# A change to a kernel

A Trainium2 kernel in raw Bass for eight cores. Each change is traced through the code before it is run; then its result is given, and at the end why.

## The inputs

From the reference program:

~~~python
D_MODEL = 4096
BATCH = 1
SEQ = 8192
DEPTH = 1
PLE_DIM = 256
HEAD_DIM = 64
ATTN_WIDTH = D_MODEL // 2
N_Q_HEADS = ATTN_WIDTH // HEAD_DIM
GQA_GROUP = 8
N_KV_HEADS = N_Q_HEADS // GQA_GROUP
KV_WIDTH = N_KV_HEADS * HEAD_DIM
WINDOW = 128
BLOCK = 128
POOL_WINDOWS = (2, 4, 8, 16)
N_POOL_GROUPS = 4
POOL_WIDTH = D_MODEL // 2
POOL_GROUP_DIM = POOL_WIDTH // N_POOL_GROUPS
IN_WIDTH = ATTN_WIDTH + 2 * KV_WIDTH + POOL_WIDTH + 2 * D_MODEL
D_FF = 11008
CONV_WIDTH = 3
RMS_EPS = 1e-6
MASK_VALUE = -1e30
kernel_name = "hybrid_swa_sink_pool_convffn_ple"
def setup_inputs(seed: int = 0) -> dict:
    key = jax.random.key(seed)
    ks = jax.random.split(key, 24)
    f32 = jnp.float32
    def w(k, shape, fan_in):
        return jax.random.normal(k, shape, f32) * (fan_in ** -0.5)
    def gain(k, n):
        return 1.0 + 0.05 * jax.random.normal(k, (DEPTH, n), f32)
    return {
        "x": jax.random.normal(ks[0], (BATCH, SEQ, D_MODEL), f32),
        "p": jax.random.normal(ks[1], (DEPTH, BATCH, SEQ, PLE_DIM), f32),
        "norm_mix_pre": gain(ks[2], D_MODEL),
        "w_in": w(ks[3], (DEPTH, D_MODEL, IN_WIDTH), D_MODEL),
        "attn_sinks": jax.random.normal(ks[4], (DEPTH, N_Q_HEADS), f32),
        "w_pool": w(ks[5], (DEPTH, N_POOL_GROUPS, POOL_GROUP_DIM, POOL_GROUP_DIM), POOL_GROUP_DIM),
        "pool_scale": 1.0 + 0.1 * jax.random.normal(ks[6], (DEPTH, POOL_WIDTH), f32),
        "w_branch_attn": w(ks[7], (DEPTH, ATTN_WIDTH, D_MODEL), ATTN_WIDTH),
        "w_branch_pool": w(ks[8], (DEPTH, POOL_WIDTH, D_MODEL), POOL_WIDTH),
        "w_out": w(ks[9], (DEPTH, D_MODEL, D_MODEL), D_MODEL),
        "norm_mix_post": gain(ks[10], D_MODEL),
        "norm_ffn_pre": gain(ks[11], D_MODEL),
        "w_up": w(ks[12], (DEPTH, D_MODEL, 2 * D_FF), D_MODEL),
        "conv_w": w(ks[13], (DEPTH, CONV_WIDTH, 2 * D_FF), CONV_WIDTH),
        "conv_b": 0.01 * jax.random.normal(ks[14], (DEPTH, 2 * D_FF), f32),
        "w_down": w(ks[15], (DEPTH, D_FF, D_MODEL), D_FF),
        "norm_ffn_post": gain(ks[16], D_MODEL),
        "norm_ple_gate": gain(ks[17], D_MODEL),
        "w_ple_gate": w(ks[18], (DEPTH, D_MODEL, D_MODEL), D_MODEL),
        "w_ple": w(ks[19], (DEPTH, PLE_DIM, D_MODEL), PLE_DIM),
        "norm_ple_post": gain(ks[20], D_MODEL),
    }
~~~

## The kernel

This version passes the check below. Parts that the changes do not touch are left out, as marked.

~~~python
import numpy as np
from contextlib import ExitStack
import concourse.bass as bass
import concourse.mybir as mybir
from concourse.bass_utils import run_bass_kernel_spmd
F32 = mybir.dt.float32
BF16 = mybir.dt.bfloat16
AF = mybir.ActivationFunctionType
ALU = mybir.AluOpType
D = 4096
NCH = 32
DFF = 11008
NFF = 86
TOK = 1024
NE = 1026
# ... lines 16 to 19 left out
EO = HALO - 2
# ... lines 21 to 26 left out
EPS = 1e-6
# ... lines 28 to 36 stand in the diff
def kf(ks, f):
# ... lines 38 to 44 left out
def plans():
# ... lines 46 to 59 left out
    dn = [[(k, 2 * g + j) for k in do for j in (0, 1)] for g in range(16)]
# ... lines 61 to 67 left out
def nblocks(name):
    return BLOCKS.get(name, 8)
def slab_table():
    seq, at, pos = [], {}, {}
# ... lines 72 to 74 left out
        pos[name] = p0 + n
# ... lines 76 to 110 left out
def GATE_ORDER(f):
    return ("ga", "ya", "gp", "yp") if f > 0 else ("ga", "gp", "ya", "yp")
def bank_table():
# ... lines 114 to 138 left out
    for j in range(NFF):
        put(("up", j, 0))
        put(("up", j, 1))
    out["total"] = tuple(n)
    return out
SLABS, AT = slab_table()
GRP = bank_table()
def end_of(key):
    n = {"k": 4, "u": 4, "pw": 2, "q": 4, "ga": 4, "gp": 4, "ya": 2, "yp": 2, "pg": 4, "pl": 1, "dn": 22, "up": 8,
         "o": 4}[key[0]]
    if key in (("o", 0), ("o", 1)):
        return AT[("o", 0)] + 8
# ... lines 151 to 180 stand in the diff
    if stage == "q" and f >= 1:
        return [5 * (f - 1) + j for j in slot_of(i)]
    if stage == "ga" and f == 0:
        return [75 + j for j in slot_of(i)] + ([80] if i == 3 else [])
    return []
def down_slab(g, pos):
    return AT[("dn", g)] + pos // 4
def build_nc():
    nc = bass.Bass("TRN2", target_bir_lowering=False)
    P = plans()
    uo, do = up_order(), down_order()
    def din(name, shape, dt=F32):
        return nc.dram_tensor(name, list(shape), dt, kind="ExternalInput").ap()
    def dscr(name, shape, dt=F32):
        return nc.dram_tensor(name, list(shape), dt, kind="Internal").ap()
    xT = din("xT", [NCH, 128, NH])
    pT_in = din("pT", [2, 128, TOK])
    wd = {n: din(n, [len(b) // nblocks(n), 128, 128 * nblocks(n)]) for n, b in P.items()}
    wv_d = din("wv", [8, 128, 1024])
# ... lines 200 to 207 left out
    out_d = nc.dram_tensor("out", [NCH, 128, TOK], F32, kind="ExternalOutput").ap()
# ... lines 209 to 213 left out
    a_d = dscr("a_scr", [NFF, 128, TOK], BF16)
    st = ExitStack()
    with st:
        def sb(name, shape, dt):
            return st.enter_context(nc.sbuf_tensor("sb_" + name, list(shape), dt))
        def sem(name):
            return st.enter_context(nc.semaphore("s_" + name))
# ... lines 221 to 227 stand in the diff
        pscale = sb("pscale", [128, 16], F32)
        esink = sb("esink", [128, 16], F32)
        invc = sb("invc", [128, 4, 18], F32)
        mask = sb("mask", [128, 2, 512], BF16)
        maskt = sb("maskt", [128, 4], BF16)
        ones_b = sb("ones_b", [128, 128], BF16)
        ones_f = sb("ones_f", [128, 128], F32)
        ones64 = sb("ones64", [128, 64], BF16)
        epst = sb("epst", [128, 1], F32)
        rstd_b = sb("rstd_b", [128, NH], F32)
# ... lines 238 to 249 left out
        SL = NE * 4
# ... lines 251 to 253 left out
        O_PO = O_AT + 16 * SZ_E
# ... lines 255 to 264 left out
        SGA = [av(O_SG, NE, F32), av(O_T, NE, F32)]
        SGP = [av(O_SG + 4104, NE, F32), av(O_T + 4104, NE, F32)]
# ... lines 267 to 269 left out
        wvt = avs(O_PO, 8, 1024, BF16)
# ... lines 271 to 274 left out
        O_S = NCH * SZ_E
        r1s = avs(O_S, 2, NE, F32)
        sqc = avs(O_S + 2 * SL, 2, NE, F32)
        accs = av(O_S + 4 * SL, NE, F32)
# ... lines 279 to 282 left out
        O_AH = NRES * 2048
        ah = avs(0, NRES, TOK, BF16)
# ... lines 285 to 290 left out
        sqe = avs(O_AH + 24576, 2, TOK, F32)
        acce = av(O_AH + 32768, TOK, F32)
        h2 = avs(0, NCH, TOK, BF16)
        O_F = 65536
# ... lines 295 to 299 left out
        sqf = avs(O_F + 13 * 4096, 2, TOK, F32)
        accf = av(O_F + 15 * 4096, TOK, F32)
# ... lines 302 to 314 stand in the diff
        s_rst = sems("r_out", 2)
        s_ao = sems("a_out", 2)
        s_ring = sems("ring_in", 8)
        s_pe = sem("slab_used")
        s_pesq = sem("squares_summed")
        s_pev = sem("v_summed")
# ... lines 321 to 327 stand in the diff
        s_v = sem("v_act")
        s_exp = sem("exp_act")
        s_den = sem("den_act")
        s_sig = sem("sigmoid_act")
        s_rcopy = sem("r_copy_act")
# ... lines 333 to 339 stand in the diff
        s_kd = sem("kd_dve")
        s_mx = sem("mx_dve")
        s_msk = sem("mask_dve")
        s_at = sem("at_dve")
        s_mgd = sem("merged_dve")
        s_x = sem("x_dve")
        s_conv_done = sem("conv_dve")
# ... lines 347 to 362 stand in the diff
        def bank3(key):
# ... lines 364 to 382 left out
        def pair_done(e, key):
            q, n = PAIR[key]
            e.wait_ge(s_pair[q], n)
        stream = [(g, k) for g in range(16) for k in range(NRES, NFF)]
        a_stored = {}
        for n, i in enumerate(j for j in uo if not NDIR <= j < NRES):
# ... lines 389 to 392 left out
        def up_index(i):
# ... lines 394 to 400 stand in the diff
                if n > 1:
# ... lines 402 to 408 left out
            def chunk(s0, ns, b0, npc, pw, rhs, before=None):
                for i in range(ns):
# ... lines 411 to 419 left out
                    mm.then_inc(s_pe, 1)
# ... lines 421 to 449 left out
            def values(n):
# ... lines 451 to 459 left out
                if n == 4:
                    t.wait_ge(s_free[1], GRP[("pw", 15)][1])
# ... lines 462 to 478 left out
            for i in range(4):
# ... lines 480 to 491 left out
                mm.then_inc(s_pe, 1)
# ... lines 493 to 499 stand in the diff
                    t.wait_ge(s_kd, 2)
                co = 256 * (i % 2)
                m = 128 if i < 9 else 2
                for k in range(NCH):
                    mm = t.matmul(out=ps[0:m, b, co:co + 256], lhsT=h0[k][:, T0 + 128 * i:T0 + 128 * i + m],
                                  rhs=wvt[k // 4][:, (k % 4) * 256:(k % 4 + 1) * 256], start=(k == 0),
# ... lines 506 to 508 left out
            def pool_maps(gi):
                t.wait_ge(s_mx, 4 * gi + 4)
# ... lines 511 to 513 left out
                for j in range(4):
# ... lines 515 to 524 left out
                    if j % 2:
                        mm.then_inc(s_pe, 1)
# ... lines 527 to 566 left out
            for i in range(8):
                w = slab(AT[("o", 0)] + i)
                for q in range(8):
                    k, f = 4 * i + q // 2, q % 2
                    if f == 0:
                        if k < 30:
                            t.wait_ge(s_land[k], 16)
# ... lines 574 to 578 left out
                mm.then_inc(s_pe, 1)
# ... lines 580 to 583 left out
            t.wait_ge(s_acc, 31)
# ... lines 585 to 593 left out
            for i in range(8):
                w = slab(AT[("up", 0)] + i)
                for q in range(8):
# ... lines 597 to 602 left out
                    if q == 7:
                        mm.then_inc(s_pe, 1)
# ... lines 605 to 616 left out
            for g in range(16):
# ... lines 618 to 621 left out
                for pos, k in enumerate(do):
                    if pos % 4 == 0:
                        w = slab(down_slab(g, pos))
# ... lines 625 to 628 left out
                    else:
# ... lines 630 to 636 stand in the diff
                        if pos == 0:
                            bd[j] = take_pair(("d", 2 * g + j))
                        q = 2 * (pos % 4) + j
                        for h in range(2):
                            mm = t.matmul(out=ps[:, bd[j] + h, :], lhsT=w[:, q * 128:(q + 1) * 128],
                                          rhs=a[:, h * 512:(h + 1) * 512], start=(pos == 0), stop=(pos == NFF - 1))
                    if pos % 4 == 3 or pos == NFF - 1:
                        mm.then_inc(s_pe, 1)
            t.wait_ge(s_acc, 62)
            pair_done(t, ("d", 28))
# ... lines 647 to 653 left out
            for i in range(12):
                w = slab(AT[("pg", 0)] + i)
                for q in range(8):
# ... lines 657 to 662 left out
                    if q == 7:
                        mm.then_inc(s_pe, 1)
                    if f == 2:
# ... lines 666 to 668 left out
                                          start=(k == 0), stop=(k == 31))
# ... lines 670 to 676 stand in the diff
                for k in range(2):
                    q = 2 * f + k
                    for h in range(2):
                        mm = t.matmul(out=ps[:, b0 + h, :], lhsT=w[:, q * 128:(q + 1) * 128],
                                      rhs=pTt[k][:, h * 512:(h + 1) * 512], start=(k == 0), stop=(k == 1))
                mm.then_inc(s_pe if f == 2 else s_pepl, 1)
            for f in range(3, 32):
                b0 = take_pair(("g", f))
                run(chunk(AT[("pg", f)], 4, b0, 2, 512, lambda k, h: h2[k][:, h * 512:(h + 1) * 512]))
                b0 = take_pair(("p", f))
                run(chunk(AT[("pl", f)], 1, b0, 2, 512, lambda k, h: pTt[k][:, h * 512:(h + 1) * 512]))
            t.wait_ge(s_acc, 93)
            pair_done(t, ("p", 31))
            pair_done(t, ("g", 31))
            pair_done(t, ("p", 30))
            pair_done(t, ("g", 30))
            for h in range(2):
# ... lines 694 to 725 stand in the diff
                        a.wait_ge(s_pesq, c - 1)
                    a.activation(out=sqh[c % 2], in_=xh[c % 4], func=AF.Square).then_inc(s_sq, 1)
            a.wait_ge(s_pe, 4)
            a.wait_ge(s_const, 4)
# ... lines 730 to 738 stand in the diff
                    a.wait_ge(s_pev, i // 2 + 1)
# ... lines 740 to 743 left out
                a.activation(out=vt[i][0:m, :], in_=ps[0:m, b, 256 * (i % 2):256 * (i % 2) + 256], func=AF.Copy,
                             scale=rstdT[0:m, i:i + 1]).then_inc(s_v, 1)
            def pool_maps(gi):
# ... lines 747 to 753 stand in the diff
                    if f == 0:
                        a.wait_ge(s_small, 32)
                    p = GRP[("pw", f)][0]
# ... lines 757 to 764 stand in the diff
                for n in att_slots(stage, f, i):
# ... lines 766 to 776 left out
                    if n < 80:
# ... lines 778 to 785 left out
                        else:
                            a.activation(out=s2(Ex), in_=ps[:, b0:b0 + 2, 0:4], func=AF.Exp,
# ... lines 788 to 794 stand in the diff
            nsig = [0]
# ... lines 796 to 802 stand in the diff
                    set_done(a, (s, f))
                    dst = (SGA if s == "ga" else SGP)[f % 2]
                    a.activation(out=dst, in_=dst, func=AF.Sigmoid).then_inc(s_sig, 1)
                if (s, f) == ("ga", 0):
                    attention("ga", 0, 3)
            for f in range(30):
                for s in GATE_ORDER(f):
                    gate(s, f)
            for s, f in (("ga", 30), ("gp", 30), ("ga", 31), ("gp", 31), ("ya", 30), ("yp", 30), ("ya", 31), ("yp", 31)):
                gate(s, f)
            def result(stage, f, src, copy, sq, acc, split, freed):
                if f >= 2 or stage:
                    a.wait_ge(s_rst[f % 2], 16 * (16 * stage + f // 2))
                a.activation(out=split(copy[f % 2]), in_=src, func=AF.Copy).then_inc(s_rcopy, 1)
                if f == 0:
                    a.activation(out=split(acc), in_=src, func=AF.Square).then_inc(freed, 1)
                    return
# ... lines 820 to 838 stand in the diff
                    if p >= 2:
# ... lines 840 to 843 left out
            sqrt(rstd_b[:, 1024:1026], ps[:, bank3(("up", 0, 0)), 400:402]).then_inc(s_sqrt, 1)
# ... lines 845 to 848 left out
                a.activation(out=gact[j % 2], in_=cv[0], func=AF.Gelu_apprx_tanh).then_inc(s_gelu, 1)
# ... lines 850 to 869 stand in the diff
                    p = (8 * i + q) // 3
                    a.wait_ge(s_x, 32 + p + 1)
                    a.activation(out=h2[p], in_=xr2[p % 9], func=AF.Copy, scale=gains[:, 4, p:p + 1]).then_inc(s_h, 1)
# ... lines 873 to 877 left out
            def sigmoid(f):
                pair_done(a, ("g", f))
                a.activation(out=SG[f % 3], in_=SG[f % 3], func=AF.Sigmoid).then_inc(s_sig, 1)
            def square3(f):
                pair_done(a, ("p", f))
                if f == 0:
                    a.activation(out=accf, in_=r3s[0], func=AF.Square).then_inc(s_rsq, 1)
                    return
                if f >= 3:
                    a.wait_ge(s_acc, 62 + f - 2)
# ... lines 888 to 935 stand in the diff
                                    op0=ALU.mult).then_inc(s_h0, 1)
# ... lines 937 to 939 left out
            def kd_chunk(f, b0):
                v.wait_ge(s_pe, 4 * f + 4)
                for hf in range(2):
                    j, p0 = 2 * f + hf, 64 * hf
                    v.memset(ap=kd[j][:, NH:KW], constant=0.0)
# ... lines 945 to 959 stand in the diff
                                op=ALU.mult).then_inc(s_free[GRP[("u", f)][0]], 1)
                set_done(v, ("u", f))
                cur, width, i = ut, 1, 0
                while width < POOL_WINDOWS[gi]:
                    dst = su[i % 2]
                    link(v.tensor_tensor(out=dst[:, 2 * width - 1:NU], in0=cur[:, 2 * width - 1:NU],
                                         in1=cur[:, width - 1:NU - width], op=ALU.add))
                    cur = dst
# ... lines 968 to 970 left out
                if f >= 6:
                    v.wait_ge(s_pe, AT[("pw", (f - 6) // 4)] + 2)
                link(v.scalar_tensor_tensor(out=mx[m], in0=cur[:, 18:NU], scalar=1.0 / POOL_WINDOWS[gi],
                                            in1=ut[:, 18:NU], op0=ALU.mult, op1=ALU.subtract))
                link(v.tensor_tensor(out=cur[:, 18:36], in0=cur[:, 18:36], in1=invc[:, gi, :], op=ALU.mult))
# ... lines 976 to 984 stand in the diff
                        m = n - 1
# ... lines 986 to 999 left out
                        ins.then_inc(s_msk, 1)
# ... lines 1001 to 1023 stand in the diff
                p = GRP[(s, f)][0]
                dst = (SGA if s in ("ga", "ya") else SGP)[q]
                if s[0] == "g":
                    nsig[0] += 1
                    sig_n[(s, f)] = nsig[0]
                    v.tensor_tensor(out=s3(dst), in0=psum3((s, f)), in1=s3(rstd_b[:, EO:EO + NE]),
                                    op=ALU.mult).then_inc(s_free[p], 1)
                    if (s, f) == ("ga", 0):
                        attention("ga", 0, 3)
                    return
                v.wait_ge(s_sig, sig_n[("ga" if s == "ya" else "gp", f)])
                v.tensor_tensor(out=s3(dst), in0=s3(dst), in1=psum3((s, f)), op=ALU.mult).then_inc(s_free[p], 1)
                if s == "yp":
                    set_done(v, ("ya", f))
                    set_done(v, ("yp", f))
                    if f < 30:
                        if f >= 2:
                            v.wait_ge(s_mst[q], 16 * (f // 2))
                        v.tensor_tensor(out=MST[q], in0=SGA[q], in1=SGP[q], op=ALU.add).then_inc(s_mgd, 1)
                    else:
                        v.tensor_tensor(out=merged[f], in0=SGA[q], in1=SGP[q], op=ALU.add).then_inc(s_mgd, 1)
                    v.wait_ge(s_mgd, f + 1)
            for f in range(30):
                for s in GATE_ORDER(f):
# ... lines 1048 to 1055 stand in the diff
            def residual(base, p, X, R, gi, w):
                link(v.scalar_tensor_tensor(out=R, in0=R, scalar=gains[:, gi, p:p + 1], in1=rstd_b[:, 0:w], op0=ALU.mult,
# ... lines 1058 to 1064 stand in the diff
                    residual(0, p, xr1[p % 10], rr1[p % 9], 1, NE)
# ... lines 1066 to 1068 left out
            def conv(j, val):
                i = uo[j]
                f = NFF + i if val else i
                u, d = ug[val], cv[val]
                v.wait_ge(s_pe, end_of(("up", j)) - (0 if val or j == 0 else 4))
                p = GRP[("up", j, val)][0]
                if j >= 1:
                    v.wait_ge(s_conv_done, 2 * j - 1 + val)
                v.tensor_tensor(out=s3(u), in0=psum3(("up", j, val)), in1=s3(rstd_b[:, 0:NE]),
                                op=ALU.mult).then_inc(s_free[p], 1)
# ... lines 1079 to 1085 left out
                v.scalar_tensor_tensor(out=d, in0=u[:, 0:TOK], scalar=convp[:, f, 0:1], in1=d, op0=ALU.mult,
                                       op1=ALU.add).then_inc(s_conv_done, 1)
                if val:
                    v.wait_ge(s_conv_done, 2 * j + 2)
                    v.wait_ge(s_gelu, j + 1)
                    if NDIR <= i < NRES:
                        dst = ah[i]
                    else:
# ... lines 1094 to 1096 left out
                        dst = aout[n % 2]
                    v.tensor_tensor(out=dst, in0=d, in1=gact[j % 2], op=ALU.mult).then_inc(s_prod, 1)
                    v.wait_ge(s_prod, j + 1)
            out_no = {i: n for n, i in enumerate(x for x in uo if not NDIR <= x < NRES)}
            v.wait_ge(s_conv, 16)
            conv(0, 0)
# ... lines 1103 to 1118 stand in the diff
                    p = (8 * i + q) // 3
# ... lines 1120 to 1125 left out
            def ple_gate(f):
                v.wait_ge(s_pe, end_of(("pg", f)) if f >= 3 else AT[("pg", 0)] + 12)
# ... lines 1128 to 1131 left out
            def ple_prod(f):
                if f < 2:
                    v.wait_ge(s_pepl, f + 1)
                else:
                    v.wait_ge(s_pe, AT[("pl", max(f, 3))] + 1 if f >= 3 else AT[("pl", 0)] + 1)
                v.wait_ge(s_sig, 64 + f + 1)
                if f >= 2:
                    v.wait_ge(s_rst[f % 2], 16 * (32 + f // 2))
                    v.wait_ge(s_rsq, f - 1)
                else:
                    v.wait_ge(s_rst[f % 2], 16 * 32)
                v.tensor_tensor(out=s2(r3s[f % 2]), in0=s2(SG[f % 3]), in1=psum2(("p", f)),
# ... lines 1144 to 1158 stand in the diff
            for p in range(NCH):
# ... lines 1160 to 1162 left out
        def counted(nbufs):
            n, out = {}, {}
            for ps_, nb in enumerate(nbufs):
# ... lines 1166 to 1169 left out
        XR, RR = counted((10, 9, 9)), counted((9, 8, 7))
# ... lines 1171 to 1173 left out
        def rr_wait(e, pass_no, p):
            b, n = RR[(pass_no, p)]
# ... lines 1176 to 1219 stand in the diff
                    y.wait_ge(s_h0, c - 3)
                y.dma_start(out=xh[c % 4], in_=xT[c]).then_inc(s_xh[c % 4], 16)
            y.dma_start(out=gains[:].rearrange("p a b -> p (a b)"), in_=gains_d).then_inc(s_gain, 16)
# ... lines 1223 to 1229 stand in the diff
            y.wait_ge(s_rstd, 1)
# ... lines 1231 to 1243 left out
            def dup(j):
                p0 = 64 * (j % 2)
                y.wait_ge(s_kd, j + 1)
# ... lines 1247 to 1272 stand in the diff
                            y.wait_ge(s_pe, AT[("ya", 30)])
                        y.wait_ge(s_mst[c % 2], 16 * (c // 2 + 1))
                        y.dma_start(out=merged[c], in_=mg_d[c]).then_inc(s_land[c], 16)
            r_stored = counted_r()
            def load_xr(pass_no, p):
                nb, bufs = ((10, xr1), (9, xr2), (9, xr3))[pass_no]
                src = (xT, x1_d, x2_d)[pass_no][p]
                if pass_no == 0:
                    src = src[:, EO:EO + NE]
                if pass_no == 1:
                    src = src[:, 2:NE]
# ... lines 1284 to 1291 left out
                b, _ = XR[(pass_no, p)]
                y.dma_start(out=bufs[p % nb], in_=src).then_inc(s_xr[b], 16)
            def load_rr(pass_no, p):
# ... lines 1295 to 1299 left out
                src = R_d[p] if pass_no == 0 else R_d[p][:, 0:TOK]
                b, _ = RR[(pass_no, p)]
                y.dma_start(out=bufs[p % nb], in_=src).then_inc(s_rr[b], 16)
# ... lines 1303 to 1317 left out
            def store_x(pass_no, p):
                y.wait_ge(s_x, 32 * pass_no + p + 1)
                src = ((xr1, 10), (xr2, 9), (xr3, 9))[pass_no]
                dst = (x1_d, x2_d, out_d)[pass_no][p]
                b, _ = XS[(pass_no, p)]
                y.dma_start(out=dst, in_=src[0][p % src[1]]).then_inc(s_xst[b], 16)
            def after_chunk(pass_no, p):
# ... lines 1325 to 1328 left out
                if p >= 2 and p - 2 + nx < NCH:
# ... lines 1330 to 1336 stand in the diff
                    store_r(0, 1)
# ... lines 1338 to 1340 left out
                    load_xr(0, (i - 60) // 4)
# ... lines 1342 to 1348 stand in the diff
            def store_a(j):
                i = uo[j]
                if not NDIR <= i < NRES:
                    y.wait_ge(s_prod, j + 1)
                    q = nst[0] % 2
                    nst[0] += 1
# ... lines 1355 to 1362 stand in the diff
                n = ringpos[0]
# ... lines 1364 to 1369 left out
                if n >= 8:
                    g0, k0 = stream[n - 8]
                    y.wait_ge(s_pe, down_slab(g0, do.index(k0)) + 1)
# ... lines 1373 to 1385 stand in the diff
                        load_stream()
                    if k >= NRES:
                        load_stream()
                    if g == 15 and k >= NRES:
                        i = (pos - NRES) // 2
                        if pos == NRES:
                            y.wait_ge(s_pe, down_slab(15, NRES - 1) + 1)
                        if i < 9 and (pos - NRES) % 2 == 0:
                            load_xr(1, i)
                        elif i < 8:
                            load_rr(1, i)
# ... lines 1397 to 1403 stand in the diff
            def tail_loads(f):
                if 20 <= f < 29:
# ... lines 1406 to 1418 stand in the diff
                after_chunk(2, p)
# ... lines 1420 to 1429 left out
        s_pepw = sem("pool_map_summed")
        s_pepl = sem("ple_summed")
# ... lines 1432 to 1460 left out
def make_in_maps(inp, cores=range(N_CORES)):
    f = lambda a: np.ascontiguousarray(np.asarray(a, dtype=np.float32))
    P = plans()
# ... lines 1464 to 1475 left out
    wpool = f(inp["w_pool"])[0]
    wpcat = np.concatenate([wpool[g] for g in range(4)], 1)
    wv = w_in[:, COL_V:COL_V + 256].reshape(8, 4, 128, 256).transpose(0, 2, 1, 3).reshape(8, 128, 1024)
    shared = dict(
# ... lines 1480 to 1483 left out
        wpool=_pack(wpcat, P["wpool"]), wout=_pack(f(inp["w_out"])[0], P["wout"]),
        wup=_pack(f(inp["w_up"])[0], P["wup"]), wdn=_pack(f(inp["w_down"])[0], P["wdn"]),
# ... lines 1486 to 1491 left out
    for c in cores:
# ... lines 1493 to 1495 left out
        pos = np.arange(c * TOK - 2, c * TOK + 16)
# ... lines 1497 to 1510 left out
~~~

## The check

Each version is built for the chip and then run in the instruction-level simulator with its race detector on. The run must end, and the outputs must be finite and agree with the reference within bounds. A version can fail by a data race, a semaphore race, a deadlock, NaN or inf, wrong values, a read of memory that it has not written, or a refusal by the build. The simulator fills memory that was never written with NaN and refuses most reads of bytes that still belong to an earlier tile.

## Change 1, to the kernel above

~~~diff
--- before.py
+++ after.py
@@ -28,9 +28,7 @@
 N_CORES = 8
 POOL_WINDOWS = (2, 4, 8, 16)
 ARENA = 172032
-N_STG = 4
-N_BF = 6
-LOOK = 4
+N_BF = 14
 NRES = 66
 NDIR = 33
 NSTREAM = NFF - NRES
@@ -151,30 +149,6 @@
     if key == ("pg", 0):
         return AT[key] + 12
     return AT[key] + n
-def cast_engine(s):
-    name = SLABS[s][0]
-    if name in ("wu", "wpool", "wup"):
-        return "act"
-    return "act" if s % 2 else "dve"
-def use_table():
-    uses = []
-    for s in range(len(SLABS)):
-        uses.append(("w", s, cast_engine(s)))
-        i = s - AT[("k", 1)] - LOOK
-        if 0 <= i < 4:
-            uses.append(("v", 2 * i, "act"))
-            uses.append(("v", 2 * i + 1, "dve"))
-        if s == AT[("pg", 0)] + LOOK:
-            uses.append(("p", 0, "act"))
-            uses.append(("p", 1, "act"))
-    n = {"act": 0, "dve": 0}
-    done, of = [], {}
-    for u, (kind, i, eng) in enumerate(uses):
-        n[eng] += 1
-        done.append((eng, n[eng]))
-        of[(kind, i)] = u
-    return uses, done, of
-USES, CAST_N, USE_OF = use_table()
 def slot_of(i):
     return (0,) if i == 0 else (1,) if i == 1 else (2,) if i == 2 else (3, 4)
 def att_slots(stage, f, i):
@@ -221,7 +195,6 @@
         def sems(name, n):
             return [sem(f"{name}{i}") for i in range(n)]
         arena = sb("arena", [128, ARENA // 2], BF16)
-        stg = [sb(f"stg{i}", [128, 1024], F32) for i in range(N_STG)]
         wbf = [sb(f"wbf{i}", [128, 1024], BF16) for i in range(N_BF)]
         gains = sb("gains", [128, 6, NCH], F32)
         convp = sb("convp", [128, 172, 4], F32)
@@ -302,13 +275,15 @@
         pTt = avs(O_F + 18 * 4096, 2, TOK, BF16)
         xr3 = avs(O_F, 9, TOK, F32)
         rr3 = avs(O_F + 19 * 4096, 7, TOK, F32)
-        s_stg = sems("stg_in", N_STG)
+        s_w = sems("slab_in", N_BF)
+        s_wv = sems("wv_in", 8)
+        s_p = sems("p_in", 2)
         s_xh = sems("xh_in", 4)
         s_gain, s_conv, s_small, s_sink, s_mask = (sem(n) for n in ("gain_in", "conv_in", "small_in", "sink_in", "mask_in"))
         s_rsrow, s_rsT = sem("rstd_row_out"), sem("rstdT_in")
         s_kdup = sems("kd_dup", 4)
         s_mst = sems("mst_out", 2)
-        s_land = sems("chunk_in", 32)
+        s_land = sems("chunk_in", 33)
         s_xr = sems("xr_in", 10)
         s_rr = sems("rr_in", 9)
         s_xst = sems("x_out", 10)
@@ -321,7 +296,6 @@
         s_pes = sem("scores_summed")
         s_pepv = sem("pv_summed")
         s_penorm = sem("norm_summed")
-        s_cact = sem("cast_act")
         s_sq = sem("square_act")
         s_sqrt = sem("sqrt_act")
         s_esink = sem("esink_act")
@@ -333,7 +307,6 @@
         s_rsq = sem("r_square_act")
         s_h = sem("h_act")
         s_gelu = sem("gelu_act")
-        s_cdve = sem("cast_dve")
         s_const = sem("const_dve")
         s_h0 = sem("h0_dve")
         s_rstd = sem("rstd_dve")
@@ -347,16 +320,13 @@
         s_prod = sem("prod_dve")
         s_r3 = sem("r3_dve")
         s_chain = sem("chain_dve")
-        s_acc = sem("acc_pool")
+        s_acc = sem("acc_dve")
         s_free = sems("set_read", 2)
         s_pair = sems("pair_read", 4)
         def s3(ap):
             return ap.rearrange("p (h n) -> p h n", h=3)
         def s2(ap):
             return ap.rearrange("p (h n) -> p h n", h=2)
-        def wait_cast(e, u):
-            eng, n = CAST_N[u]
-            e.wait_ge(s_cact if eng == "act" else s_cdve, n)
         def set_done(e, key):
             p, n = GRP[key]
             e.wait_ge(s_free[p], n)
@@ -394,7 +364,7 @@
             return uo.index(i)
         def tensor(t):
             def slab(s):
-                wait_cast(t, USE_OF[("w", s)])
+                t.wait_ge(s_w[s % N_BF], 16 * (s // N_BF + 1))
                 return wbf[s % N_BF]
             def take(key):
                 p, n = GRP[key]
@@ -493,7 +463,7 @@
             t.wait_ge(s_sqrt, 1)
             run(chunk(AT[("k", 1)], 4, 0, 3, NHP, lambda k, h: h0[k][:, h * NHP:(h + 1) * NHP]))
             for q in range(8):
-                wait_cast(t, USE_OF[("v", q)])
+                t.wait_ge(s_wv[q], 16)
             for i in range(10):
                 b = (6, 6, 7, 7, 3, 3, 4, 4, 5, 5)[i]
                 if i == 4:
@@ -630,7 +600,7 @@
                         a = ah[k]
                         if g == 0:
                             if k < NDIR:
-                                t.wait_ge(s_land[k % 32], 16 * down_land(k))
+                                t.wait_ge(s_land[k], 16 * down_land(k))
                             else:
                                 t.wait_ge(s_prod, up_index(k) + 1)
                     for j in range(2):
@@ -670,7 +640,7 @@
                         mm.then_inc(s_pesq, 1)
             t.wait_ge(s_sqrt, 5)
             for q in range(2):
-                wait_cast(t, USE_OF[("p", q)])
+                t.wait_ge(s_p[q], 16)
             w = slab(AT[("pl", 0)])
             for f in range(3):
                 b0 = take_pair(("p", f))
@@ -694,32 +664,9 @@
                 mm = t.matmul(out=ps[:, h, :], lhsT=ones_f[:], rhs=accf[:, h * 512:(h + 1) * 512], start=True, stop=True)
             mm.then_inc(s_penorm, 1)
         def scalar(a):
-            nxt = [0]
-            def cast_to(s):
-                while nxt[0] < len(USES) and (USES[nxt[0]][0] != "w" or USES[nxt[0]][1] <= s):
-                    u = nxt[0]
-                    kind, i, eng = USES[u]
-                    nxt[0] += 1
-                    if eng != "act":
-                        continue
-                    a.wait_ge(s_stg[u % N_STG], 16 * (u // N_STG + 1))
-                    if kind == "w":
-                        if i >= N_BF:
-                            a.wait_ge(s_pe, i - N_BF + 1)
-                        w = 128 * nblocks(SLABS[i][0])
-                        dst, src = wbf[i % N_BF][:, 0:w], stg[u % N_STG][:, 0:w]
-                    elif kind == "v":
-                        dst, src = wvt[i], stg[u % N_STG][:]
-                    else:
-                        a.wait_ge(s_pe, AT[("pg", 0)])
-                        dst, src = pTt[i], stg[u % N_STG][:]
-                    a.activation(out=dst, in_=src, func=AF.Copy).then_inc(s_cact, 1)
-            def step(s):
-                cast_to(s + LOOK)
             def sqrt(dst, src):
                 return a.activation(out=dst, in_=src, func=AF.Sqrt, bias=epst[:])
             for i in range(4):
-                step(i)
                 for c in range(8 * i, 8 * i + 8):
                     a.wait_ge(s_xh[c % 4], 16 * (c // 4 + 1))
                     if c >= 2:
@@ -730,9 +677,6 @@
             sqrt(s3(rstd_b[:, 0:NH]), ps[:, 0:3, 0:NHP]).then_inc(s_sqrt, 1)
             a.wait_ge(s_sink, 16)
             a.activation(out=esink[:], in_=esink[:], func=AF.Exp).then_inc(s_esink, 1)
-            for i in range(4):
-                step(4 + i)
-            step(8)
             a.wait_ge(s_rsT, 32)
             for i in range(10):
                 if i % 2 == 0:
@@ -747,7 +691,6 @@
                 for j in range(4):
                     f = 4 * gi + j
                     if j % 2 == 0:
-                        step(AT[("pw", gi)] + j // 2)
                         a.wait_ge(s_pepw, 2 * gi + j // 2 + 1)
                     else:
                         a.wait_ge(s_pe, AT[("pw", gi)] + j // 2 + 1)
@@ -757,8 +700,6 @@
                     a.activation(out=s3(po[f]), in_=psum3(("pw", f)), func=AF.Copy,
                                  scale=pscale[:, f:f + 1]).then_inc(s_free[p], 1)
             for f in range(16):
-                for i in range(4):
-                    step(AT[("u", f)] + i)
                 if f % 4 == 1 and f > 4:
                     pool_maps(f // 4 - 1)
             def attention(stage, f, i):
@@ -788,7 +729,6 @@
                                          scale=0.125).then_inc(s_exp, 1)
             for f in range(16):
                 for i in range(4):
-                    step(AT[("q", f)] + i)
                     attention("q", f, i)
                 if f == 1:
                     pool_maps(3)
@@ -796,7 +736,6 @@
             def gate(s, f):
                 n = 4 if s[0] == "g" else 2
                 for i in range(n):
-                    step(AT[(s, f)] + i)
                     if (s, f) == ("ga", 0) and i < 3:
                         attention("ga", 0, i)
                 if s[0] == "g":
@@ -820,19 +759,13 @@
                 if f >= 3:
                     a.wait_ge(s_acc, 31 * stage + f - 2)
                 a.activation(out=split(sq[f % 2]), in_=src, func=AF.Square).then_inc(freed, 1)
-            for i in range(8):
-                step(AT[("o", 0)] + i)
             for f in range(32):
-                if f >= 2:
-                    for i in range(4):
-                        step(AT[("o", f)] + i)
                 a.wait_ge(s_pe, end_of(("o", f)))
                 result(0, f, psum3(("o", f)), r1s, sqc, accs, s3, s_free[GRP[("o", f)][0]])
             a.wait_ge(s_penorm, 1)
             bn = bank3(("o", 30))
             sqrt(s3(rstd_b[:, 0:NE]), ps[:, bn:bn + 3, 0:NP]).then_inc(s_sqrt, 1)
             for i in range(8):
-                step(AT[("up", 0)] + i)
                 for p in range(4 * i, 4 * i + 4):
                     a.wait_ge(s_x, p + 1)
                     a.activation(out=h1[p], in_=xr1[p % 10], func=AF.Copy, scale=gains[:, 2, p:p + 1]).then_inc(s_h, 1)
@@ -850,20 +783,15 @@
             gelu(0)
             for j in range(1, NFF):
                 for v in range(2):
-                    for i in range(4):
-                        step(AT[("up", j)] + 4 * v + i)
                     if v == 0:
                         gelu(j)
             for g in range(16):
-                for i in range(22):
-                    step(AT[("dn", g)] + i)
                 for f in (2 * g, 2 * g + 1):
                     a.wait_ge(s_pe, end_of(("dn", g)))
                     result(1, f, psum2(("d", f)), r2s, sqe, acce, s2, s_pair[PAIR[("d", f)][0]])
             a.wait_ge(s_penorm, 2)
             sqrt(s2(rstd_b[:, 0:TOK]), ps[:, 0:2, :]).then_inc(s_sqrt, 1)
             for i in range(12):
-                step(AT[("pg", 0)] + i)
                 for q in range(8):
                     if (8 * i + q) % 3:
                         continue
@@ -888,48 +816,28 @@
                 a.activation(out=sqf[f % 2], in_=r3s[f % 2], func=AF.Square).then_inc(s_rsq, 1)
             for f in range(3):
                 sigmoid(f)
-            step(AT[("pl", 0)])
             for f in range(3):
                 square3(f)
             for f in range(3, 32):
-                for i in range(4):
-                    step(AT[("pg", f)] + i)
                 sigmoid(f)
-                step(AT[("pl", f)])
                 square3(f)
             a.wait_ge(s_penorm, 3)
             sqrt(s2(rstd_b[:, 0:TOK]), ps[:, 0:2, :]).then_inc(s_sqrt, 1)
         def vector(v):
-            nxt, nchain = [0], [0]
-            def cast_to(s):
-                while nxt[0] < len(USES) and (USES[nxt[0]][0] != "w" or USES[nxt[0]][1] <= s):
-                    u = nxt[0]
-                    kind, i, eng = USES[u]
-                    nxt[0] += 1
-                    if eng != "dve":
-                        continue
-                    v.wait_ge(s_stg[u % N_STG], 16 * (u // N_STG + 1))
-                    if kind == "w":
-                        if i >= N_BF:
-                            v.wait_ge(s_pe, i - N_BF + 1)
-                        w = 128 * nblocks(SLABS[i][0])
-                        dst, src = wbf[i % N_BF][:, 0:w], stg[u % N_STG][:, 0:w]
-                    else:
-                        dst, src = wvt[i], stg[u % N_STG][:]
-                    v.tensor_copy(out=dst, in_=src).then_inc(s_cdve, 1)
-            def step(s):
-                cast_to(s + LOOK)
+            nchain = [0]
             def link(ins):
                 nchain[0] += 1
                 ins.then_inc(s_chain, 1)
                 v.wait_ge(s_chain, nchain[0])
+            def accumulate(acc, sq, n):
+                v.tensor_tensor(out=acc, in0=acc, in1=sq, op=ALU.add).then_inc(s_acc, 1)
+                v.wait_ge(s_acc, n)
             def recip(w):
                 return v.reciprocal(out=rstd_b[:, 0:w], in_=rstd_b[:, 0:w])
             for t_, c in ((ones_b, 1.0 / D), (ones_f, 1.0 / D), (ones64, 1.0), (epst, EPS)):
                 v.memset(ap=t_[:], constant=c).then_inc(s_const, 1)
             v.wait_ge(s_gain, 16)
             for i in range(4):
-                step(i)
                 for c in range(8 * i, 8 * i + 8):
                     v.wait_ge(s_xh[c % 4], 16 * (c // 4 + 1))
                     v.tensor_scalar(out=h0[c], in0=xh[c % 4], scalar1=gains[:, 0, c:c + 1], scalar2=None,
@@ -945,15 +853,10 @@
                     v.tensor_tensor(out=s3(kd[j][p0:p0 + 64, 0:NH]), in0=ps[p0:p0 + 64, b0:b0 + 3, 0:NHP],
                                     in1=s3(rstd_b[p0:p0 + 64, 0:NH]), op=ALU.mult).then_inc(s_kd, 1)
             kd_chunk(0, 3)
-            for i in range(4):
-                step(4 + i)
             kd_chunk(1, 0)
-            step(8)
             v.memset(ap=vt[9], constant=0.0).then_inc(s_kd, 1)
             v.wait_ge(s_small, 32)
             for f in range(16):
-                for i in range(4):
-                    step(AT[("u", f)] + i)
                 gi = f // 4
                 v.wait_ge(s_pe, end_of(("u", f)))
                 v.tensor_tensor(out=s3(ut), in0=psum3(("u", f), NUP), in1=s3(rstd_b[:, UO:UO + NU]),
@@ -976,9 +879,6 @@
                 v.tensor_tensor(out=mx[m][:, 0:18], in0=cur[:, 18:36], in1=ut[:, 18:36],
                                 op=ALU.subtract).then_inc(s_mx, 1)
                 v.wait_ge(s_mx, f + 1)
-                if f % 4 == 1 and f > 4:
-                    for i in range(2):
-                        step(AT[("pw", f // 4 - 1)] + i)
             def attention(stage, f, i):
                 for n in att_slots(stage, f, i):
                     if n > 0:
@@ -1001,23 +901,18 @@
             v.wait_ge(s_mask, 48)
             for f in range(16):
                 for i in range(4):
-                    step(AT[("q", f)] + i)
                     if i < 3:
                         attention("q", f, i)
                 v.wait_ge(s_pe, end_of(("q", f)))
                 v.tensor_tensor(out=s3(at[f]), in0=psum3(("q", f)), in1=s3(rstd_b[:, EO:EO + NE]),
                                 op=ALU.mult).then_inc(s_free[0], 1)
                 attention("q", f, 3)
-                if f == 1:
-                    for i in range(2):
-                        step(AT[("pw", 3)] + i)
             nsig = [0]
             sig_n = {}
             def gate(s, f):
                 q = f % 2
                 n = 4 if s[0] == "g" else 2
                 for i in range(n):
-                    step(AT[(s, f)] + i)
                     if (s, f) == ("ga", 0) and i < 3:
                         attention("ga", 0, i)
                 v.wait_ge(s_pe, end_of((s, f)))
@@ -1048,8 +943,11 @@
                     gate(s, f)
             for s, f in (("ga", 30), ("gp", 30), ("ga", 31), ("gp", 31), ("ya", 30), ("yp", 30), ("ya", 31), ("yp", 31)):
                 gate(s, f)
-            for s in range(AT[("o", 0)], AT[("up", 0)]):
-                step(s)
+            for f in range(1, 32):
+                if f == 1:
+                    set_done(v, ("o", 0))
+                set_done(v, ("o", f))
+                accumulate(accs, sqc[f % 2], f)
             v.wait_ge(s_sqrt, 2)
             recip(NE).then_inc(s_rstd, 1)
             v.wait_ge(s_rstd, 2)
@@ -1058,7 +956,6 @@
                                             op1=ALU.mult))
                 v.tensor_tensor(out=X, in0=X, in1=R, op=ALU.add).then_inc(s_x, 1)
             for i in range(8):
-                step(AT[("up", 0)] + i)
                 for p in range(4 * i, 4 * i + 4):
                     v.wait_ge(s_rr[p % 9], 16 * (p // 9 + 1))
                     v.wait_ge(s_xr[p % 10], 16 * (p // 10 + 1))
@@ -1103,16 +1000,16 @@
             conv(0, 1)
             for j in range(1, NFF):
                 for val in range(2):
-                    for i in range(4):
-                        step(AT[("up", j)] + 4 * val + i)
                     conv(j, val)
-            for s in range(AT[("dn", 0)], AT[("pg", 0)]):
-                step(s)
+            for f in range(1, 32):
+                if f == 1:
+                    pair_done(v, ("d", 0))
+                pair_done(v, ("d", f))
+                accumulate(acce, sqe[f % 2], 31 + f)
             v.wait_ge(s_sqrt, 4)
             recip(TOK).then_inc(s_rstd, 1)
             v.wait_ge(s_rstd, 4)
             for i in range(12):
-                step(AT[("pg", 0)] + i)
                 for q in range(8):
                     if (8 * i + q) % 3:
                         continue
@@ -1144,15 +1041,18 @@
                                 op=ALU.mult).then_inc(s_pair[PAIR[("p", f)][0]], 1)
             for f in range(3):
                 ple_gate(f)
-            step(AT[("pl", 0)])
+            def ple_square(f):
+                v.wait_ge(s_rsq, f + 1)
+                accumulate(accf, sqf[f % 2], 62 + f)
             for f in range(3):
                 ple_prod(f)
+                if f == 2:
+                    ple_square(1)
             for f in range(3, 32):
-                for i in range(4):
-                    step(AT[("pg", f)] + i)
                 ple_gate(f)
-                step(AT[("pl", f)])
                 ple_prod(f)
+                ple_square(f - 1)
+            ple_square(31)
             v.wait_ge(s_sqrt, 6)
             recip(TOK).then_inc(s_rstd, 1)
             v.wait_ge(s_rstd, 6)
@@ -1176,44 +1076,25 @@
             e.wait_ge(s_rr[b], n)
         XS = counted((10, 9, 9))
         def down_land(k):
-            return (1 if k % 32 < 30 else 0) + k // 32 + 1
+            return 2 if k < 30 else 1
         def gpsimd(g):
-            def accumulate(acc, sq, done, n):
-                for f in range(1, 32):
-                    done(f)
-                    if f > 1:
-                        g.wait_ge(s_acc, n + f - 1)
-                    g.tensor_tensor(out=acc, in0=acc, in1=sq[f % 2], op=ALU.add).then_inc(s_acc, 1)
-            accumulate(accs, sqc, lambda f: out_squared(g, f), 0)
-            accumulate(acce, sqe, lambda f: down_squared(g, f), 31)
-            accumulate(accf, sqf, lambda f: g.wait_ge(s_rsq, f + 1), 62)
-        def out_squared(e, f):
-            if f == 1:
-                set_done(e, ("o", 0))
-            set_done(e, ("o", f))
-        def down_squared(e, f):
-            if f == 1:
-                pair_done(e, ("d", 0))
-            pair_done(e, ("d", f))
+            def fetch(s):
+                name, idx = SLABS[s]
+                if s >= N_BF:
+                    g.wait_ge(s_pe, s - N_BF + 1)
+                g.dma_start(out=wbf[s % N_BF][:, 0:128 * nblocks(name)], in_=wd[name][idx]).then_inc(s_w[s % N_BF], 16)
+            for s in range(8):
+                fetch(s)
+            for q in range(8):
+                g.dma_start(out=wvt[q], in_=wv_d[q]).then_inc(s_wv[q], 16)
+            for s in range(8, AT[("pg", 0)] + 4):
+                fetch(s)
+            g.wait_ge(s_pe, AT[("pg", 0)])
+            for q in range(2):
+                g.dma_start(out=pTt[q], in_=pT_in[q]).then_inc(s_p[q], 16)
+            for s in range(AT[("pg", 0)] + 4, len(SLABS)):
+                fetch(s)
         def sync(y):
-            nxt = [0]
-            def fetch_to(s):
-                while nxt[0] < len(USES) and (USES[nxt[0]][0] != "w" or USES[nxt[0]][1] <= s):
-                    u = nxt[0]
-                    kind, i, _ = USES[u]
-                    nxt[0] += 1
-                    if u >= N_STG:
-                        wait_cast(y, u - N_STG)
-                    dst = stg[u % N_STG][:]
-                    if kind == "w":
-                        name, idx = SLABS[i]
-                        src = wd[name][idx]
-                        dst = stg[u % N_STG][:, 0:128 * nblocks(name)]
-                    else:
-                        src = wv_d[i] if kind == "v" else pT_in[i]
-                    y.dma_start(out=dst, in_=src).then_inc(s_stg[u % N_STG], 16)
-            def step(s):
-                fetch_to(s + LOOK)
             def load_x(c):
                 if c >= 4:
                     y.wait_ge(s_sq, c - 3)
@@ -1223,7 +1104,6 @@
             for c in range(3):
                 load_x(c)
             for i in range(4):
-                step(i)
                 for c in range(8 * i, 8 * i + 8):
                     if c + 3 < NCH:
                         load_x(c + 3)
@@ -1247,26 +1127,13 @@
                 y.dma_start(out=kd[j][64 - p0:128 - p0, 0:NH], in_=kd[j][p0:p0 + 64, 0:NH]).then_inc(s_kdup[j], 16)
             dup(0)
             dup(1)
-            for i in range(4):
-                step(4 + i)
             dup(2)
             dup(3)
-            step(8)
             first_gate = AT[("ga", 0)]
-            for s in range(AT[("u", 0)], first_gate):
-                step(s)
-            def gates(f):
-                for s in GATE_ORDER(f):
-                    for i in range(4 if s[0] == "g" else 2):
-                        step(AT[(s, f)] + i)
             for f in range(30):
-                gates(f)
                 y.wait_ge(s_mgd, f + 1)
                 y.dma_start(out=mg_d[f], in_=MST[f % 2]).then_inc(s_mst[f % 2], 16)
-            for s in range(AT[("ga", 30)], AT[("ya", 30)]):
-                step(s)
             for i in range(8):
-                step(AT[("ya", 30)] + i)
                 for c in range(30):
                     if min(7, c // 4) == i:
                         if c == 0:
@@ -1330,7 +1197,6 @@
                     load_xr(pass_no, p - 2 + nx)
             o0 = AT[("o", 0)]
             for s in range(o0, AT[("up", 0)]):
-                step(s)
                 i = s - o0
                 if i == 7:
                     store_r(0, 0)
@@ -1342,7 +1208,6 @@
                 if i >= 62 and (i - 62) % 4 == 0 and (i - 62) // 4 < 9:
                     load_rr(0, (i - 62) // 4)
             for i in range(8):
-                step(AT[("up", 0)] + i)
                 for p in range(4 * i, 4 * i + 4):
                     after_chunk(0, p)
             nst = [0]
@@ -1355,8 +1220,6 @@
                     y.dma_start(out=a_d[i], in_=aout[q]).then_inc(s_ao[q], 16)
             store_a(0)
             for j in range(1, NFF):
-                for i in range(8):
-                    step(AT[("up", j)] + i)
                 store_a(j)
             ringpos = [0]
             def load_stream():
@@ -1373,13 +1236,11 @@
                 y.dma_start(out=ring[n % 8], in_=a_d[k]).then_inc(s_ring[n % 8], 16)
             for g in range(16):
                 for pos, k in enumerate(do):
-                    if pos % 4 == 0:
-                        step(down_slab(g, pos))
                     if g == 0 and pos < NDIR:
                         if pos == 0:
                             y.wait_ge(s_pe, AT[("dn", 0)])
                         stored_a(y, pos)
-                        y.dma_start(out=ah[pos], in_=a_d[pos]).then_inc(s_land[pos % 32], 16)
+                        y.dma_start(out=ah[pos], in_=a_d[pos]).then_inc(s_land[pos], 16)
                     if g == 0 and 50 <= pos < 56:
                         if pos == 50:
                             y.wait_ge(s_prod, NFF)
@@ -1397,7 +1258,6 @@
                 store_r(1, 2 * g)
                 store_r(1, 2 * g + 1)
             for i in range(12):
-                step(AT[("pg", 0)] + i)
                 for q in range(8):
                     if (8 * i + q) % 3 == 0:
                         after_chunk(1, (8 * i + q) // 3)
@@ -1406,13 +1266,9 @@
                     load_xr(2, f - 20)
                 if 22 <= f < 29:
                     load_rr(2, f - 22)
-            step(AT[("pl", 0)])
             for f in range(3):
                 store_r(2, f)
             for f in range(3, 32):
-                for i in range(4):
-                    step(AT[("pg", f)] + i)
-                step(AT[("pl", f)])
                 store_r(2, f)
                 tail_loads(f)
             for p in range(NCH):
~~~

### Trace

1. The hunks, in order.
   - Constants: `N_STG`, `LOOK` go; `N_BF` 6 to 14.
   - `cast_engine`, `use_table`, `wait_cast` go; the `stg` tiles go.
   - Semaphores: `s_stg`, `s_cact`, `s_cdve` go; `s_w` (14), `s_wv` (8), `s_p` (2) come; `s_land` 32 to 33.
   - PE: `slab` waits `s_w`; values wait `s_wv`, ple waits `s_p`; the down phase waits `s_land[k]`.
   - ACT and DVE: all casts and `step` calls go. DVE gains `accumulate` over `accs`, `acce`, `accf`.
   - gpsimd: its adds go; it now issues every weight, `wvt` and `pTt` DMA.
   - sync: all `step` calls go; `ah[pos]` lands on `s_land[pos]`; `down_land` is 2 below 30, else 1.

2. Space and semaphore counts. `stg` freed 4*4096 = 16384 bytes a partition; eight more `wbf` tiles take 8*2048 = 16384. The net is 0. Semaphores: 6 removed, 25 added. The printed lists, with the new ones, come to roughly 170, under the 256 on the core that the Trainium skill's overview gives, of which some are reserved.

3. Legality of the new DMA. `wd` is F32 and `wbf` BF16, so the DMA casts. The Trainium skill's DMA page allows a cast only from GpSimd, and `g.dma_start` is there. `wvt` and `pTt` are BF16 views filled from `wv_d` and `pT_in`, by the same queue. Widths match: `128 * nblocks(name)` on both sides.

4. Slab slots. `fetch(s)` waits `s_pe >= s - 13` from s = 14 on. Slab 0 is unguarded, slot 0, `s_w[0]` reaches 16, PE waits 16*(0+1). Slab 14 waits `s_pe >= 1`, slot 0, value 32, PE waits 32. Slab 1000: 1000 % 14 = 6, 1000 // 14 = 71, waits `s_pe >= 987`, PE waits 1152. Can two DMAs in flight share one semaphore? The second is issued only after PE's increment for the first slab, which follows PE's wait on the full count. One in flight per slot, so the DMA page's warning on shared semaphores is met.

5. Can gpsimd's order deadlock? Slabs 0 to 7, then eight `wvt`, then 8 onward. PE needs `wvt` after k1 (slabs 4 to 7), all issued unguarded. Near the end it fetches to `AT[("pg", 0)] + 3`, waits `s_pe >= AT[("pg", 0)]`, loads `pTt`, then goes on; PE reaches that count with slabs already fetched. No cycle.

6. `pTt` guard. It lies at O_F + 73728 = 139264 to 143360. O_AH = 66*2048 = 135168; `sqe` starts at 159744, `acce` at 167936. If the ring holds this span, its last readers are the down matmuls, closed by `g.wait_ge(s_pe, AT[("pg", 0)])`. If `r2s[1]` held it, ACT's result 31 and its store would clash. The old version passing under the race detector favours the ring. `xr2` and `rr2` need 17*4096 = 69632 bytes, which from 65536 ends exactly at O_AH; their offset lines are left out.

7. `wvt` guard. Formerly v0 was cast at ACT's `step(4)`, after `a.wait_ge(s_pe, 4)`, and v1 on DVE after `kd_chunk(0, 3)`. Now all eight DMAs start with no wait, into O_PO to O_PO + 16384. Does an early buffer, `xh` or `sqh`, lie there? Their offsets are among the lines left out. `po`, the named tenant, is written by ACT only after pool maps, after the V matmuls on PE. Nothing printed shows an overlap; this stays an unseen point.

8. `accs` on DVE. f = 1: `set_done(("o", 0))` says ACT's square into `accs` is complete, `set_done(("o", 1))` says `sqc[1]` is; the add raises `s_acc` to 1 and DVE waits 1. ACT at f = 3 overwrites `sqc[1]` after `s_acc >= 1`. f = 31 gives 31, PE waits 31. The self-wait orders the accumulator's read after its write, which the Trainium skill's VectorE page demands on one engine. DVE is past its gates here, and PE's o chunks need from it only, through ACT, its adds of earlier results, so no cycle.

9. `acce`. Values 32 to 62; ACT waits `31 + f - 2`, PE waits 62. DVE reaches it after the last `conv`, whose inputs (PE up, ACT gelu) precede all down results in those engines' orders. It runs through.

10. `accf`. DVE order: prod 0, 1, 2, square 1, then gate f, prod f, square f-1, last square 31. Square 1 waits `s_rsq >= 2` and raises 63, also covering ACT's initial write of `accf`. ACT `square3(3)` waits 62 + 1 = 63: met. Loop f = 3: `s_sig` 68 needs ACT past `square3(2)`, which has no `s_acc` wait; prod 3 waits `s_rsq >= 2`. Middle f = 17: prod needs sigmoid 17, behind `square3(16)`, which waits 62 + 14 = 76; DVE has already done square 15, 77. Then square 16 waits `s_rsq >= 17`. Last: square 30 gives 92, square 31 gives 93, PE's wait. No deadlock, and no `sqf` buffer is overwritten early.

11. `s_land`. Merged loads give 16 to indices 0 to 29. `ah[0]` takes index 0 to 32, `down_land(0)` = 2; `ah[30]` to `ah[32]` give 16, `down_land` 1. Index 32 exists with 33 entries. The two loads on one index are separated by `y.wait_ge(s_pe, AT[("dn", 0)])`, long after PE's o wait.

12. Pacing lost on sync. Merged reloads: c = 0 waits `s_pe >= AT[("ya", 30)]`, covering all h0 readers for later c too. `load_xr(0, ...)` at i >= 60 stands after `store_r(0, 0)` and `store_r(0, 1)`; a stored o result implies that PE finished the ya/yp matmuls. `ah` loads wait `AT[("dn", 0)]`, ring loads `s_prod >= NFF`, pass 1 loads `down_slab(15, NRES - 1) + 1`. Pass 2 loads follow `store_r(2, f)`, f >= 20.

13. Waits lost on ACT and DVE. `vt` writes on ACT sit behind `s_pev`; the `vt[9]` memset behind `kd_chunk(1, 0)`, `s_pe >= 8`. u, q, gate, o and conv each wait on `end_of`, ahead of any old cast guard. Conv's writes over `xr1` bytes, while the last stores read them, would need waits in the lines left out.

14. Weighing. Counts, slots and cycles all close. The riskiest new access is the unguarded early `wvt` DMA, with the `pTt` DMA next, closed by `g.wait_ge(s_pe, AT[("pg", 0)])`. For `wvt`, no printed early tenant of O_PO appears, and its readers are held by `t.wait_ge(s_wv[q], 16)`. If the forecast fails, a data race there is likeliest. A pass is expected.

Verdict before the run: it passes the check (chance of passing: 73 in 100).

### Result

The version passed the check. It also gave the right result on a Trainium2 chip.

## Why change 1 passed

A near version failed with a semaphore race:

~~~text
SemaphoreRace: PE (I-36503) waits for semaphore $141 s_chunk_in0 >= 32, which can be met by SP (I-55666) (incremented it to 32) and also by SP (I-55730) (incremented it to 48): on hardware the wait may pass after either.
~~~

From that version to this one:

~~~diff
--- before.py
+++ after.py
@@ -284,5 +284,5 @@
         s_kdup = sems("kd_dup", 4)
         s_mst = sems("mst_out", 2)
-        s_land = sems("chunk_in", 32)
+        s_land = sems("chunk_in", 33)
         s_xr = sems("xr_in", 10)
         s_rr = sems("rr_in", 9)
@@ -601,5 +601,5 @@
                         if g == 0:
                             if k < NDIR:
-                                t.wait_ge(s_land[k % 32], 16 * down_land(k))
+                                t.wait_ge(s_land[k], 16 * down_land(k))
                             else:
                                 t.wait_ge(s_prod, up_index(k) + 1)
@@ -1077,5 +1077,5 @@
         XS = counted((10, 9, 9))
         def down_land(k):
-            return (1 if k % 32 < 30 else 0) + k // 32 + 1
+            return 2 if k < 30 else 1
         def gpsimd(g):
             def fetch(s):
@@ -1241,5 +1241,5 @@
                             y.wait_ge(s_pe, AT[("dn", 0)])
                         stored_a(y, pos)
-                        y.dma_start(out=ah[pos], in_=a_d[pos]).then_inc(s_land[pos % 32], 16)
+                        y.dma_start(out=ah[pos], in_=a_d[pos]).then_inc(s_land[pos], 16)
                     if g == 0 and 50 <= pos < 56:
                         if pos == 50:
~~~

The easiest place to break is the load of the stored chunks at the start of the down phase. With every `step` gone, sync issues `ah[0]` to `ah[32]` held only by `AT[("dn", 0)]` and `stored_a`; no printed line keeps it behind PE's reads.

With 32 semaphores and `pos % 32`, `ah[0]` raised `chunk_in0` from 16 to 32 and `ah[32]` to 48, while PE waited for 32 for `k` = 0. The message names that wait with the SP increments to 32 (I-55666) and 48 (I-55730). The DMA page gives the rule: with two DMAs in flight on one semaphore, the later one's early engine increments can fill the count before the first has landed.

Here `s_land[pos]` with 33 entries gives `ah[32]` a semaphore of its own, and `down_land` is 2 below 30, else 1. Indices 0 to 29 still count twice, but the `AT[("dn", 0)]` wait comes after PE's o wait for 16.

The kernel before the change also folded 32 onto 0. There `step(down_slab(0, 32))` fetched to slab `AT[("dn", 0)] + 12`, waiting for the cast of slab + 8, which waited for `s_pe` >= `AT[("dn", 0)] + 3`. Whether that put PE past its wait for `ah[0]` depends on `do`, which is left out.

The trace in hindsight. The forecast was right. Step 11 decided the place the near version breaks: index 32 exists, and the double use of 0 to 29 is separated by `AT[("dn", 0)]`. It did not connect the 33rd entry with the pacing that `step` gave; step 12, on that pacing, names only the wait on `AT[("dn", 0)]` for these loads.

Step 2 is false: "come to roughly 170". The printed lists hold 154 semaphores, still under the 256 on the core, of which some are reserved.

Steps 6 and 7 rested on left-out offsets, and step 6 also on a guess about which buffer holds the `pTt` bytes. Step 13 left the stores behind `conv` to unseen waits. The passing run reported no race at any of these places, and the chip gave the right result.

To carry over. When pacing waits are removed from a queue that issues DMAs, list each semaphore that two of its loads share while a consumer waits for the first load's count alone, and check that a remaining wait puts the second load after that wait or after the first load's full count; a modulo index hides such sharing.
